# A change to a kernel

A Trainium2 kernel in Tile. Each change is traced through the code before it is run; then its result is given, and at the end why.

## The inputs

From the reference program:

~~~python
D_MODEL = 1024
BATCH = 1
SEQ = 512
DEPTH = 1
MEM_LEN = 256
POOL_WIDTH = D_MODEL // 2
POOL_WINDOWS = (2, 4, 8, 16)
POOL_GROUPS = len(POOL_WINDOWS)
POOL_GROUP_WIDTH = POOL_WIDTH // POOL_GROUPS
DIFF_HEADS = 4
DIFF_HEAD_DIM = 64
DIFF_V_DIM = 2 * DIFF_HEAD_DIM
Q_WIDTH = DIFF_HEADS * 2 * DIFF_HEAD_DIM
ATTN_WIDTH = DIFF_HEADS * DIFF_V_DIM
MIX_WIDTH = POOL_WIDTH + ATTN_WIDTH
IN_PROJ_WIDTH = POOL_WIDTH + 2 * Q_WIDTH + ATTN_WIDTH + MIX_WIDTH
Q_BLOCK = 128
ROPE_THETA = 10000.0
CROSS_HEADS = 4
CROSS_HEAD_DIM = D_MODEL // CROSS_HEADS
D_FF = 4 * D_MODEL
NORM_EPS = 1e-6
NEG_BIG = -1e30
kernel_name = "hybrid_pool_diffattn_gated_block"
_drawn_inputs = setup_inputs
def setup_inputs(seed: int = 0) -> dict:
    key = jax.random.key(seed)
    ks = jax.random.split(key, 24)
    f32 = jnp.float32
    def nrm(k, shape, scale):
        return jax.random.normal(k, shape, f32) * scale
    def gain(k, shape):
        return 1.0 + 0.02 * jax.random.normal(k, shape, f32)
    L = DEPTH
    return {
        "x": jax.random.normal(ks[0], (BATCH, SEQ, D_MODEL), f32),
        "mem": jax.random.normal(ks[1], (BATCH, MEM_LEN, D_MODEL), f32),
        "g_mix": gain(ks[2], (L, D_MODEL)),
        "w_in": nrm(ks[3], (L, D_MODEL, IN_PROJ_WIDTH), D_MODEL ** -0.5),
        "w_pool": nrm(ks[4], (L, POOL_GROUPS, POOL_GROUP_WIDTH, POOL_GROUP_WIDTH), POOL_GROUP_WIDTH ** -0.5),
        "pool_scale": gain(ks[5], (L, POOL_WIDTH)),
        "lambda_q1": nrm(ks[6], (L, DIFF_HEAD_DIM), 0.1),
        "lambda_k1": nrm(ks[7], (L, DIFF_HEAD_DIM), 0.1),
        "lambda_q2": nrm(ks[8], (L, DIFF_HEAD_DIM), 0.1),
        "lambda_k2": nrm(ks[9], (L, DIFF_HEAD_DIM), 0.1),
        "g_subln": gain(ks[10], (L, DIFF_V_DIM)),
        "w_out": nrm(ks[11], (L, MIX_WIDTH, D_MODEL), MIX_WIDTH ** -0.5),
        "g_cross": gain(ks[12], (L, D_MODEL)),
        "g_mem": gain(ks[13], (L, D_MODEL)),
        "w_cq": nrm(ks[14], (L, D_MODEL, D_MODEL), D_MODEL ** -0.5),
        "w_ckv": nrm(ks[15], (L, D_MODEL, 2 * D_MODEL), D_MODEL ** -0.5),
        "w_co": nrm(ks[16], (L, D_MODEL, D_MODEL), D_MODEL ** -0.5),
        "g_mlp": gain(ks[17], (L, D_MODEL)),
        "w_up": nrm(ks[18], (L, D_MODEL, D_FF), D_MODEL ** -0.5),
        "w_down": nrm(ks[19], (L, D_FF, D_MODEL), D_FF ** -0.5),
        "g_final": gain(ks[20], (D_MODEL,)),
    }
def setup_inputs(seed=0):
    import zlib
    import numpy as np
    out = dict(_drawn_inputs(seed))
    spreads = {}
    factors = {'g_mix': 4.334,
     'pool_scale': 8.0,
     'lambda_q1': 6.903,
     'lambda_k2': 8.0,
     'g_subln': 24.222,
     'g_cross': 8.0,
     'g_mem': 8.0,
     'g_mlp': 12.853,
     'g_final': 8.795}
    for name, (base, spread) in spreads.items():
        noise = np.random.default_rng([zlib.crc32(name.encode()), seed]).standard_normal(out[name].shape)
        drawn = base * np.exp(spread * noise) if base else spread * noise
        out[name] = jnp.asarray(drawn.astype(out[name].dtype))
    for name, factor in factors.items():
        out[name] = (out[name] * factor).astype(out[name].dtype)
    return out
~~~

## The kernel

This version passes the check below. Parts that the changes do not touch are left out, as marked.

~~~python
import heapq
import math
from contextlib import ExitStack, nullcontext
import numpy as np
import concourse.bass as bass
import concourse.tile as tile
from concourse import mybir
from concourse._compat import with_exitstack
F32 = mybir.dt.float32
F32R = mybir.dt.float32r
AF = mybir.ActivationFunctionType
ALU = mybir.AluOpType
AX = mybir.AxisListType
P = 128
T = 512
D = 1024
KC = D // P
NT = T // P
M = 256
MT = M // P
FF = 4096
NG = FF // (P * KC)
H = 4
EPS = 1e-6
LAM_INIT = 0.8 - 0.6 * math.exp(-0.3 * 0)
WINDOWS = (2, 4, 8, 16)
PAD = 16
START, SPACE, SOFTMAX, ATTEND, FINISH, POOLING = 20, 6, 15, 3, 6, 23
MEMIN, EARLY, LATE = 16, [4, 5, 6, 0, 1], [2, 7, 3]
WARM = 8
ON_POOL = (1, 3, 5, 7), (1, 3, 5)
STAT1, STATM, TURN = 16, 20, 5
RIGHT_START, RIGHT_SPACE = 12, 10
CO_ORDER = 0, 4, 1, 5, 2, 6, 3, 7
PARTS = "A11", "A12", "A21", "A22"
ORDER = "A11", "A12", "s1", "s2", "s3", "A22", "s4"
CHAIN_ORDER = "A11", "s3", "s2", "A12", "s1", "A22", "s4"
CHAIN_LIST = "A11", "s3", "s1", "s2", "A12", "A22", "s4"
FIRST_ORDER = "A11", "s1", "A12", "s2", "s3", "A22", "s4"
DOWN_ORDER = "A11", "s1", "s2", "A12", "s3", "s4", "A22"
PLAN = "k0 q0 q1 k1 q2 q3 g4 k2 g5 g6 k3 g7 u0 u1 u2 u3 g0 g1 g2 g3"
G_MIX, G_CROSS, G_MEM, G_MLP, PSCALE, GSUB, LAMS = 0, 8, 16, 24, 32, 36, 37
NG_COL = LAMS
NVEC = 4 * 64
COS, SIN, MASK, RCNT = 0, 512, 1024, 1536
NCST = RCNT + 4 * PAD
@with_exitstack
def block_kernel(ctx: ExitStack, tc: tile.TileContext, x0g, xT, memT, wv, wm, wst, wcq, wdn, wckv, wpool, vecs, csts, idn, gfin, out):
    nc = tc.nc
    ctx.enter_context(tc.manual_schedule(engines={mybir.EngineType.PE}))
    pool = ctx.enter_context(tc.tile_pool(name="sb", bufs=1))
    first, early = ExitStack(), ExitStack()
    stage = first.enter_context(tc.tile_pool(name="stage", bufs=1))
    apool = early.enter_context(tc.tile_pool(name="early", bufs=1))
    mid, late = {}, {}
    psum = ctx.enter_context(tc.tile_pool(name="ps", bufs=1, space=bass.MemoryType.PSUM))
    nc.scalar.add_instruction(
        mybir.InstLoadActFuncSet(
            name=nc.get_next_instruction_name(), act_func_set_id=6, ins=[], outs=[],
            engine=mybir.EngineType.Activation,
# ... lines 61 to 63 left out
    def nm(s):
        uid[0] += 1
        return f"{s}_{uid[0]}"
    EARLY_TAGS = ("at", "gate", "padu", "pad", "cst")
    STAGE_TAGS = ("tmp", "ss", "rstd", "rrow", "rscr", "ssm", "mrstd")
    LATE_TAGS = ("tmp", "mraw", "mhl", "sums", "few", "raws")
    MID_TAGS = ("mfac", "mraw")
    def sb(tag, shape, bufs, dt=F32):
        if tag in MID_TAGS and not late:
            return mid["pool"].tile(shape, dt, tag=tag, name=nm(tag), bufs=bufs)
        if tag in STAGE_TAGS and not late:
            return stage.tile(shape, dt, tag=tag, name=nm(tag), bufs=bufs)
        p = apool if tag in EARLY_TAGS else late["pool"] if tag in LATE_TAGS else pool
        return p.tile(shape, dt, tag=tag, name=nm(tag), bufs=bufs)
    def tmp(dt=F32):
        return sb("tmp", [P, T], 3 if late else 10, dt)
    def small(n=1):
        return sb("small", [P, 4], 24)[:, :n]
    def pair(tag, bufs):
        return sb(tag, [P, 2, T], bufs, F32R)
    def ps(tag, bufs):
        return psum.tile([P, T], F32, tag=tag, name=nm(tag), bufs=bufs)
    def acc():
        return ps("acc", 2)
    def f(ap):
        return ap.bitcast(F32)
    V = nc.vector
    G = nc.gpsimd
    WPOOL = ()
    ROPE_E, MERGE_E, MLO_E, ZLO_E = G, G, G, G
    S = nc.scalar
    def mm3(o, lh, ll, rh, rl, start, stop, free=False):
        nc.tensor.matmul(o, lh, rh, start=start, stop=False, skip_group_check=free)
        nc.tensor.matmul(o, lh, rl, start=False, stop=False, skip_group_check=free)
        nc.tensor.matmul(o, ll, rh, start=False, stop=stop, skip_group_check=free)
    def split(hi, lo, src, eng=V):
        S.copy(hi, src)
        eng.tensor_tensor(lo, src, f(hi), op=ALU.subtract)
    home = sb("vx", [P, 608], 1)
    vx = home[:, :NG_COL + T]
    vec = vx[:, :NG_COL]
    cst = sb("cst", [P, NCST], 1)
    FIRST = NG_COL + M
    nc.sync.dma_start(vx[:, :FIRST], x0g[:, :FIRST])
    cos_r = cst[:, COS:COS + T]
    sin_r = cst[:, SIN:SIN + T]
    mask = cst[:, MASK:MASK + T]
    ident = sb("ident", [P, P], 1)
    idle = tmp(mybir.dt.bfloat16)
    V.memset(idle, 0.0)
    warm = ps("acc", 2)
    for j in range(WARM):
        nc.tensor.matmul(warm, idle[:, :P], idle, start=j == 0, stop=j == WARM - 1)
    eps = home[:, 560:561]
    V.memset(eps, EPS)
    one_f = sb("onef", [P, P], 1)
    V.memset(one_f, 1.0)
    ones = sb("ones", [P, P], 1, F32R)
    V.tensor_copy(ones, one_f)
    blocks = []
    def add(src):
        blocks.append(src)
        return len(blocks) - 1
    raw, ready, made = {}, {}, set()
    def fetch(key, src, tag, bufs):
        if key not in raw:
            raw[key] = sb(tag, [P, D], bufs)
            nc.sync.dma_start(raw[key], src)
        return raw[key]
    def part(key, name):
        n = PARTS.index(name)
        if key[0] == "dn":
            return wdn[KC * key[1] + 2 * n + key[3]]
        return (wcq if key[0] == "cq" else wst)[4 * key[1] + n]
    def sibling(key, name):
        return key[:2] + (name,) + key[3:]
    def load(i):
        if i >= len(blocks):
            return
        key = blocks[i]
        if isinstance(key, tuple):
            name, n = key[2], 3 if key[0] == "cq" else 5
            if name in ("s1", "s3"):
                first, then = ("A22", "A21") if name == "s1" else ("A21", "A11")
                if key not in raw:
                    r = fetch(key, part(key, first), "mraw", n)
                    nc.gpsimd.dma_start(r, part(key, then), accum_op=ALU.add)
            elif name in PARTS:
                fetch(key, part(key, name), "mraw" if name == "A11" else "wraw", n if name == "A11" else 3)
        elif i < 2 and i not in raw:
            r = raw[i] = sb("wraw", [P, D], 3)
            nc.sync.dma_start(r[:, :T], blocks[i][:, :T])
            if i == 0:
                nc.sync.dma_start(vx[:, FIRST:], x0g[:, FIRST:])
            load_x(2 * i + 1)
            nc.sync.dma_start(r[:, T:], blocks[i][:, T:])
        else:
            fetch(i, blocks[i], "wraw", 3)
    def combined(key):
        if key[2] in ("s2", "s4"):
            r = raw[sibling(key, "s1")]
            if key[0] != "dn" or key[2] == "s2":
                V.tensor_tensor(r, r, raw[sibling(key, "A11" if key[2] == "s2" else "A12")], op=ALU.add)
            return r
        return raw[key]
    def prep(i):
        if i >= len(blocks) or i in made:
            return
        made.add(i)
        load(i)
        r = combined(blocks[i]) if isinstance(blocks[i], tuple) else raw[i]
        if i >= FIRST_UP and (i - FIRST_UP + 4) % 5 > 2:
            hi = sb("mhl", [P, D], 4, F32R)
            lo = sb("mhl", [P, D], 4, F32R)
        else:
            hi = sb("whi", [P, D], 3, F32R)
            lo = sb("wlo", [P, D], 3, F32R)
        if i == 0:
            V.tensor_copy(hi[:, :T], r[:, :T])
            V.tensor_tensor(lo[:, :T], r[:, :T], f(hi[:, :T]), op=ALU.subtract)
            split(hi[:, T:], lo[:, T:], r[:, T:])
        elif i == 1:
            for c in (slice(T), slice(T, D)):
                split(hi[:, c], lo[:, c], r[:, c])
        else:
            split(hi, lo, r, G if i in WPOOL else V)
        if isinstance(blocks[i], tuple) and blocks[i][0] == "dn" and blocks[i][2] == "s2":
            nc.gpsimd.dma_start(r, part(blocks[i], "A12"), accum_op=ALU.add)
        ready[i] = (hi, lo)
    def weights(i):
        far = 4 if i >= FIRST_UP else 0
        for j in range(i, i + 4 + far):
            if j < FIRST_CQ or (mid if j < FIRST_UP else late):
                load(j)
        for j in range(i, i + 3 + far // 4):
            if j < FIRST_CQ or (mid if j < FIRST_UP else late):
                prep(j)
        return ready.pop(i)
    def rsqrt(dst, ssum, scale, v, l, by=None):
        V.tensor_scalar(v, ssum, scale, EPS, op0=ALU.mult, op1=ALU.add)
        S.activation(l, ssum, AF.Ln, bias=eps, scale=scale)
        S.activation(dst, l, AF.Exp, scale=-0.5)
        S.activation(l, dst, AF.Square)
        V.scalar_tensor_tensor(l, l, -0.5, v, op0=ALU.mult, op1=ALU.mult)
        if by is not None:
            by(dst)
        V.scalar_tensor_tensor(dst, l, 1.5, dst, op0=ALU.add, op1=ALU.mult)
    def split_sq(sq, w, eng=V):
        hi = tmp(F32R)[:, :w]
        lo = tmp(F32R)[:, :w]
        split(hi, lo, sq, eng)
        return hi, lo
    def bcast_sum(o, hi, lo):
        nc.tensor.matmul(o, ones, hi, start=True, stop=False)
        nc.tensor.matmul(o, ones, lo, start=False, stop=True)
    def rstd_full(sp, scratch, w=T):
        o = ps("tr", 2)[:, :w]
        bcast_sum(o, *sp)
        r = sb("rstd", [P, w], 1) if w == T else sb("mrstd", [P, w], 1)[:, :w]
        rsqrt(r, o, 1.0 / D, scratch, tmp()[:, :w])
        return r
    def rstd_rows(sp, n):
        hi, lo = sp
        o = ps("tr", 2)
        for i in range(n):
            c = slice(i * P, (i + 1) * P)
            nc.tensor.matmul(o[:, 2 * i:2 * i + 2], hi[:, c], ones[:, :2], start=True, stop=False)
            nc.tensor.matmul(o[:, 2 * i:2 * i + 2], lo[:, c], ones[:, :2], start=False, stop=True)
        r = sb("rrow", [P, 16], 2)[:, :2 * n]
        rsqrt(r, o[:, :2 * n], 1.0 / D, sb("rscr", [P, 8], 4)[:, :2 * n], sb("rscr", [P, 8], 4)[:, :2 * n])
        return r
    def accumulate(ss, k, src, w=T):
        if k == 0:
            S.activation(ss, src, AF.Square)
        else:
            sq = tmp()[:, :w]
            S.activation(sq, src, AF.Square)
            V.tensor_tensor(ss, ss, sq, op=ALU.add)
    def scaled(hi, lo, src, g):
        S.activation(hi, src, AF.Copy, scale=g)
        V.scalar_tensor_tensor(lo, src, g, f(hi), op0=ALU.mult, op1=ALU.subtract)
    clock = [0]
    due = []
    def after(steps, fn, *args):
        heapq.heappush(due, (clock[0] + steps, uid[0], fn, args))
        uid[0] += 1
    def run_due():
        while due and due[0][0] <= clock[0]:
            _, _, fn, args = heapq.heappop(due)
            fn(*args)
    def tick(n=1):
        for _ in range(n):
            clock[0] += 1
            run_due()
    def flush():
        while due:
            clock[0] = max(clock[0], due[0][0])
            run_due()
    def tile_mm(o, w, rhs, ks=range(KC), first=True, last=True):
        ks = list(ks)
        for n, k in enumerate(ks):
            c = slice(k * P, (k + 1) * P)
            mm3(o, w[0][:, c], w[1][:, c], rhs[k][0], rhs[k][1],
                first and n == 0, last and n == len(ks) - 1)
            tick()
    WU, WQ, WK, WGATE, WOUT, WCO = 0, 4, 8, 12, 20, 28
    base = {"u": WU, "q": WQ, "k": WK, "g": WGATE}
    plan = [(e[0], int(e[1])) for e in
            PLAN.split()]
    where = {}
    for k in range(4):
        where["v", k] = add(wv[k])
    for kind, m in plan:
        where[kind, m] = add(wm[base[kind] + m])
    for m in range(KC):
        where["out", m] = add(wm[WOUT + m])
    for m in range(KC):
        where["mk", m] = add(wckv[m])
    for half in range(2):
        for k in range(4):
            where["mv", half, k] = add(wckv[KC + 4 * half + k])
    FIRST_CQ = len(blocks)
    for n in range(2):
# ... lines 287 to 290 left out
    FIRST_UP = len(blocks)
# ... lines 292 to 298 left out
    def W(*key):
        return weights(where[key])
# ... lines 301 to 303 left out
    st = {}
    def load_x(k):
        xr[k] = tmp()
        nc.sync.dma_start(xr[k], xT[:, k, :])
    def x_in(k):
        pr = pair("xg", 8)
        for c in (slice(M), slice(M, T)) if k == 0 else (slice(T),):
            scaled(pr[:, 0, c], pr[:, 1, c], xr[k][:, c], vec[:, G_MIX + k:G_MIX + k + 1])
        xg[k] = (pr[:, 0, :], pr[:, 1, :])
# ... lines 313 to 328 left out
        lam, lsum, gsub = few[:, :4], few[:, 4:8], few[:, 8:9]
# ... lines 330 to 338 left out
    def v_proj():
        o = [ps("sc", 3), ps("sc", 3), ps("sc", 3), ps("av", 1)]
        tbs = [slice(i * P, (i + 1) * P) for i in range(NT)]
        for b in range(4):
            wh, wl = W("v", b)
            for kk in range(2):
                k = 2 * b + kk
                if k not in xg:
                    x_in(k)
                c = slice(kk * T, (kk + 1) * T)
                for some in (range(2), range(2, NT)) if k == 0 else (range(NT),):
                    for i in some:
                        nc.tensor.matmul(o[i], xg[k][0][:, tbs[i]], wh[:, c], start=k == 0, stop=False)
                    for i in some:
                        nc.tensor.matmul(o[i], xg[k][1][:, tbs[i]], wh[:, c], start=False, stop=False)
                    for i in some:
                        nc.tensor.matmul(o[i], xg[k][0][:, tbs[i]], wl[:, c], start=False, stop=k == KC - 1)
                accumulate(ss, k, xr[k])
        sp = split_sq(ss, T)
        def stats():
            r = rstd_full(sp, ss)
            st["rstd"] = r
            rr = rstd_rows(sp, NT)
            V.tensor_tensor(cos_r, cos_r, r, op=ALU.mult)
            V.tensor_tensor(sin_r, sin_r, r, op=ALU.mult)
            vs = []
            for i in range(NT):
                vh = sb("vr", [P, T], 8, F32R)
                vl = sb("vr", [P, T], 8, F32R)
                scaled(vh, vl, o[i], rr[:, 2 * i:2 * i + 1])
                vs.append((vh, vl))
            st["v"] = vs
            lambdas()
        after(3, stats)
    def qk_proj(which, h):
        o = acc()
        tile_mm(o, W(which, h), xg)
        a, b = tmp(), tmp()
        for j in range(4):
            S.copy(b[32 * (j ^ 1):32 * (j ^ 1) + 32, :], o[32 * j:32 * j + 32, :])
        V.tensor_tensor(a, o, cos_r, op=ALU.mult)
        ROPE_E.tensor_tensor(b, b, sin_r, op=ALU.mult)
        nc.gpsimd.tensor_tensor(a, a, b, op=ALU.add)
        s = pair("s", 6)
        top, bot = slice(0, 64), slice(64, 128)
        S.copy(s[top, 0, :], a[top, :])
        V.tensor_tensor(s[bot, 0, :], a[top, :], f(s[top, 0, :]), op=ALU.subtract)
        S.copy(s[bot, 1, :], a[bot, :])
        V.tensor_tensor(s[top, 1, :], a[bot, :], f(s[bot, 1, :]), op=ALU.subtract)
        st[which, h] = s
        if which == "k":
            z = pair("s", 6)
            nc.sync.dma_start(f(z[top, :, :]), f(s[bot, :, :]))
            nc.sync.dma_start(f(z[bot, :, :]), f(s[top, :, :]))
            st["z", h] = z
    def scores(h, i):
        q, k, z = st["q", h], st["k", h], st["z", h]
        n = P * (i + 1)
        tb = slice(i * P, (i + 1) * P)
        es, sm = [], small(2)
        for c in range(2):
            o = ps("sc", 3)
            nc.tensor.matmul(o[:, :n], q[:, c, tb], k[:, c, :n], start=True, stop=False)
            nc.tensor.matmul(o[:, :n], q[:, c, tb], z[:, c, :n], start=False, stop=True)
            e, mn = tmp(), small()
            with tc.high_priority():
                V.tensor_tensor_reduce(e[:, :n], o[:, :n], mask[:, T - n:], -0.125, 3.0e38,
                                       ALU.add, ALU.min, mn)
                S.activation(e[:, :n], e[:, :n], AF.Exp, bias=mn, scale=-1.0, accum_out=sm[:, c:c + 1])
            es.append(e)
        V.reciprocal(sm, sm)
        V.tensor_tensor(sm[:, 1:2], sm[:, 1:2], st["lam"], op=ALU.mult)
        S.activation(es[1][:, :n], es[1][:, :n], AF.Copy, scale=sm[:, 1:2])
        V.scalar_tensor_tensor(es[0][:, :n], es[0][:, :n], sm[:, 0:1], es[1][:, :n],
                               op0=ALU.mult, op1=ALU.subtract)
        after(SOFTMAX, flip, h, i, es[0])
    def flip(h, i, a):
        if i == 0:
            st["at", h] = (sb("at", [P, NT, T], 2, F32R), sb("at", [P, NT, T], 2, F32R))
        at = st["at", h]
        n = P * (i + 1)
        tr = ps("tr", 2)
        for b in range(i + 1):
            nc.tensor.transpose(tr[:, b * P:(b + 1) * P], a[:, b * P:(b + 1) * P], ident)
        src = tr[:, :n].rearrange("p (b t) -> p b t", t=P)
        split(at[0][:, :i + 1, i * P:(i + 1) * P], at[1][:, :i + 1, i * P:(i + 1) * P], src)
        if i == NT - 1:
            after(ATTEND, attend, h)
    def attend(h):
        at = st["at", h]
        o = ps("av", 1)
        e = slice(h * P, (h + 1) * P)
        for b in range(NT):
            vh, vl = st["v"][b]
            mm3(o[:, b * P:], vh[:, e], vl[:, e], at[0][:, b, b * P:], at[1][:, b, b * P:],
                b == 0, b == NT - 1)
        sq = tmp()
        S.activation(sq, o, AF.Square)
        sp = split_sq(sq, T)
        def finish():
            s = ps("tr", 2)
            bcast_sum(s, *sp)
            y = tmp()
            rsqrt(y, s, 1.0 / P, sq, tmp(),
                  lambda r: V.scalar_tensor_tensor(r, o, st["gsub"], r, op0=ALU.mult, op1=ALU.mult))
            merge(4 + h, y)
        after(FINISH, finish)
    gate, mixed, pooled = {}, {}, {}
    def gate_proj(m):
        o = acc()
        tile_mm(o, W("g", m), xg)
        g = sb("gate", [P, T], 3)
        V.tensor_tensor(g, o, st["rstd"], op=ALU.mult)
        t = tmp()
        S.activation(t, g, AF.Abs)
        S.activation(t, t, AF.Exp, scale=-1.0)
        S.activation(t, t, AF.Ln, bias=one_f[:, 0:1])
        V.scalar_tensor_tensor(g, g, 0.0, t, op0=ALU.min, op1=ALU.subtract)
        S.activation(g, g, AF.Exp)
        gate[m] = g
        if m in pooled:
            merge(m, pooled[m])
    def merge(m, y):
        eng = MERGE_E if m < 4 else V
        eng.tensor_tensor(y, y, gate.pop(m), op=ALU.mult)
        pr = pair("mix", 8)
        split(pr[:, 0, :], pr[:, 1, :], y, MLO_E if m < 4 else V)
        mixed[m] = (pr[:, 0, :], pr[:, 1, :])
    def pool_weights():
        r = sb("wraw", [P, D], 3)[:, :T]
        nc.sync.dma_start(r, wpool)
        p = pair("s", 6)
        split(p[:, 0, :], p[:, 1, :], r)
        st["wp"] = p
    def u_proj(g):
        if g == 0:
            pool_weights()
        w = WINDOWS[g]
        o = acc()
        tile_mm(o, W("u", g), xg)
        u = sb("padu", [P, PAD + T], 2)
        V.memset(u[:, :PAD], 0.0)
        V.tensor_tensor(u[:, PAD:], o, st["rstd"], op=ALU.mult)
        cur, step = u, 1
        while step < w:
            nxt = sb("pad", [P, PAD + T], 2)
            V.memset(nxt[:, :PAD], 0.0)
            nc.gpsimd.tensor_tensor(nxt[:, PAD:], cur[:, PAD:], cur[:, PAD - step:PAD + T - step], op=ALU.add)
            cur, step = nxt, 2 * step
        z = tmp()
        V.scalar_tensor_tensor(z[:, PAD:], cur[:, 2 * PAD:], 1.0 / w, u[:, 2 * PAD:],
                               op0=ALU.mult, op1=ALU.subtract)
        V.tensor_tensor(z[:, :PAD], cur[:, PAD:2 * PAD], cst[:, RCNT + PAD * g:RCNT + PAD * (g + 1)], op=ALU.mult)
        V.tensor_tensor(z[:, :PAD], z[:, :PAD], u[:, PAD:2 * PAD], op=ALU.subtract)
        sp = split_sq(z, T, ZLO_E)
        after(POOLING, pool_mix, g, sp)
    def pool_mix(g, sp):
        y = ps("tr", 2)
        c = slice(g * P, (g + 1) * P)
        mm3(y, st["wp"][:, 0, c], st["wp"][:, 1, c], sp[0], sp[1], True, True)
        if g % 2 == 0:
            st["pooled"] = sb("s", [P, 2, T], 6)
        t = st["pooled"][:, g % 2, :]
        S.activation(t, y, AF.Copy, scale=vec[:, PSCALE + g:PSCALE + g + 1])
        pooled[g] = t
        if g in gate:
            merge(g, t)
    v_proj()
    tiles = {"q": lambda m: qk_proj("q", m), "k": lambda m: qk_proj("k", m), "g": gate_proj, "u": u_proj}
    for n, (kind, m) in enumerate(plan):
        if n == 2:
            for j in range(H * NT):
                after(START + SPACE * j, scores, j // NT, j % NT)
        tiles[kind](m)
    res = {}
    def residual(m, o):
        t = res[m]
        V.tensor_tensor(t, o, t, op=ALU.add)
    def projection(key, rhs, early, late, done, between=None, order=range(KC)):
        held = []
        for m in order[:3]:
            w = W(key, m)
            o = ps("sc", 3)
            tile_mm(o, w, rhs, early, True, False)
            held.append((o, w))
        if between:
            between()
        for m, (o, w) in zip(order, held):
            tile_mm(o, w, rhs, late, False, True)
            done(m, o)
        for m in order[3:]:
# ... lines 530 to 532 left out
    def mem_in():
        mg = {}
        sm = sb("ssm", [P, M], 1)
        for k2 in range(KC // 2):
            t = st["mem"][k2 // 2][:, k2 % 2 * T:(k2 % 2 + 1) * T]
            pr = pair("s", 6)
            for kk in range(2):
                k = 2 * k2 + kk
# ... lines 541 to 545 left out
        sp = split_sq(sm, M)
        def stats():
            st["mrstd"] = rstd_full(sp, sm, M)
            st["mrow"] = rstd_rows(sp, MT)
        after(STATM, stats)
    def mem_k(m):
        o = acc()[:, :M]
        tile_mm(o, W("mk", m), st["mg"])
        t = tmp()[:, :M]
        V.tensor_tensor(t, o, st["mrstd"], op=ALU.mult)
        if m % 2 == 0:
            st["mkp"] = pair("mix", 8)
        p, c = st["mkp"], slice((m % 2) * M, (m % 2 + 1) * M)
        split(p[:, 0, c], p[:, 1, c], t)
        st["mk", m] = (p[:, 0, c], p[:, 1, c])
# ... lines 561 to 576 left out
    A, B = slice(0, M), slice(M, T)
    class Right(dict):
        def __init__(self, col, tag, bufs, tag2, bufs2):
            super().__init__((n, {}) for n in ("B11", "T1", "B21", "B22", "T2", "T3", "T4"))
            self.col, self.pair, self.pair2 = col, (tag, bufs), (tag2, bufs2)
            self.kept, self.both, self.half, self.rest = {}, {}, None, []
        def parts(self, name, k, pr, c):
            self[name][k] = (pr[:, 0, c], pr[:, 1, c])
        def gain(self, m):
            return vec[:, self.col + m:self.col + m + 1]
        def add(self, m):
            k, t, g = m % 4, res[m], self.gain(m)
            pr = pair(*self.pair)
            if late:
                if m < 4:
                    self.both[k] = sb("raws", [P, 2, T], 4)
                x = self.both[k][:, 0, :] if m < 4 else tmp()
            else:
                x = tmp()
            if m < 4:
                S.activation(x, t, AF.Copy, scale=g)
                V.tensor_tensor(x[:, B], x[:, A], x[:, B], op=ALU.subtract)
                self.kept[k] = x[:, B]
                split(pr[:, 0, :], pr[:, 1, :], x)
                self.parts("B11", k, pr, A)
                self.parts("T1", k, pr, B)
                return
            S.activation(x, t, AF.Copy, scale=g)
            b12 = (self.both[k][:, 0, :] if late else tmp())[:, :M]
            S.activation(b12, res[k][:, B], AF.Copy, scale=self.gain(k))
            y = self.both[k][:, 1, :] if late else tmp()
            V.scalar_tensor_tensor(y[:, A], x[:, B], -1.0, self.kept[k], op0=ALU.mult, op1=ALU.subtract)
            V.tensor_tensor(y[:, B], x[:, B], b12, op=ALU.subtract)
            p2 = pair(*self.pair2)
            split(p2[:, 0, :], p2[:, 1, :], y)
            self.parts("T2", k, p2, A)
            self.parts("T3", k, p2, B)
            self.parts("B21", k, pr, A)
            self.parts("B22", k, pr, B)
            if m < KC - 1:
                self.finish(k, x, y, pr)
            else:
                self.rest.append((k, x, y, pr))
        def finish(self, k, x, y, pr):
            split(pr[:, 0, :], pr[:, 1, :], x)
            V.scalar_tensor_tensor(y[:, A], y[:, A], -1.0, x[:, A], op0=ALU.mult, op1=ALU.subtract)
            if k % 2 == 0:
                self.half = pair(*self.pair2)
            c = slice(k % 2 * M, k % 2 * M + M)
            split(self.half[:, 0, c], self.half[:, 1, c], y[:, A])
            self.parts("T4", k, self.half, c)
        def last(self):
            for r in self.rest:
                self.finish(*r)
    ss1 = sb("ss", [P, T], 1)
    rcross = Right(G_CROSS, "xg", 8, "mfac", 6)
    def done_out(m, o):
        residual(m, o)
        accumulate(ss1, m, res[m])
    middle = ExitStack()
    def settle():
        flush()
        sb("edge", [P, 48], 1)
        early.close()
        mid["pool"] = middle.enter_context(tc.tile_pool(name="mid", bufs=1))
        for m in range(KC):
            res[m] = sb("vr", [P, T], 8)
            nc.sync.dma_start(res[m], xT[:, m, :])
        st["mem"] = [sb("mraw", [P, D], 3) for _ in range(2)]
        for j, t in enumerate(st["mem"]):
            nc.sync.dma_start(t, memT[:, 4 * j:4 * j + 4, :])
        after(MEMIN, mem_in)
    projection("out", mixed, EARLY, LATE, done_out, settle)
    sp1 = split_sq(ss1, T)
    def stats1():
        r = rstd_rows(sp1, NT)
        st["r1"] = [r[:, 2 * i:2 * i + 1] for i in range(NT)]
        V.tensor_scalar(r, r, 1.0 / 16.0, None, op0=ALU.mult)
    after(STAT1, stats1)
    cross_o = {}
    def cross_scores(h, tag, bufs):
        es = []
        for j in range(NT // 2):
            o = ps(tag, bufs)
            for b in range(2):
                i = 2 * j + b
                tb = slice(i * P, (i + 1) * P)
                for c in range(2):
                    q, k = st["cq", 2 * h + c], st["mk", 2 * h + c]
                    mm3(o[:, b * M:(b + 1) * M], q[0][:, tb], q[1][:, tb], k[0], k[1], c == 0, c == 1)
            mx, sm = small(2), small(2)
            V.tensor_reduce(mx, o.rearrange("p (b m) -> p b m", b=2), axis=AX.X, op=ALU.max, negate=True)
            e = tmp()
            for b in range(2):
# ... lines 671 to 682 left out
            tr = ps("tr", 2)
# ... lines 684 to 708 left out
    mem_v(1)
    def seven(key, n, order, factors, finish, bank={}, homes={}):
        u, five = dict(homes), None
        def plus(new, o, old):
            if new not in u:
                u[new] = tmp()
            V.tensor_tensor(u[new], o, u[old], op=ALU.add)
# ... lines 716 to 744 left out
    def two(t):
        return t.rearrange("p (j t) -> p j t", j=2)
    RIGHT = {"A11": "B11", "s2": "T2", "s1": "T1", "s3": "T3", "A12": "B21", "A22": "T4", "s4": "B22"}
    def block_product(w, rhs, o, onto=False):
        for i in range(2):
            for k in range(4):
                e = slice((4 * i + k) * P, (4 * i + k + 1) * P)
                mm3(o[:, i * M:(i + 1) * M], w[0][:, e], w[1][:, e], *rhs[k],
                    not onto and i == 0 and k == 0, i == 1 and k == 3, True)
                if k % 2:
                    tick()
    def quads(tag, bufs, store, j0):
        x, y = ((pair(tag, bufs), pair(tag, bufs)) for _ in range(2))
        for i in range(2):
            store(j0 + i, (x[0][:, i, :], x[1][:, i, :]))
            store(j0 + 2 + i, (y[0][:, i, :], y[1][:, i, :]))
        return {c: (q[0][:, :, h], q[1][:, :, h])
                for c, q, h in (("11", x, A), ("12", x, B), ("21", y, A), ("22", y, B))}
    def cross_query(n):
        def store(m, p):
            st["cq", m] = p
        q = quads("s", 6, store, 4 * n)
        def finish(c, t, sign):
            hi, lo = q[c]
            t = two(t)
            if sign > 0:
                split(hi, lo, t)
            else:
                S.activation(hi, t, AF.Copy, scale=sign)
                V.scalar_tensor_tensor(lo, t, sign, f(hi), op0=ALU.mult, op1=ALU.subtract)
# ... lines 775 to 791 left out
    def done_co(m, o):
        with tc.high_priority() if m in CO_ORDER[-2:] else nullcontext():
            residual(m, o)
            right.add(m)
        if m == KC - 1:
            right.last()
    def renew():
        flush()
        middle.close()
        first.close()
        late["pool"] = ctx.enter_context(tc.tile_pool(name="late", bufs=1))
# ... lines 803 to 805 left out
    def square_sum(t, i, col):
        S.activation(tmp(), rows[t, i], AF.Square, accum_out=sums[:, col:col + 1])
    def turn(i, t):
        o = ps("tr", 2) if t % 2 else acc()
# ... lines 810 to 823 left out
    def gather(t, i, o, c=slice(T), minus=False):
        y, o, n = rows[t, i][:, c], o[:, c], (6 if minus else 2) * NT + t
        V.scalar_tensor_tensor(y, o, sums[:, n:n + 1], y, op0=ALU.mult, op1=ALU.add)
    gf = []
    few = {}
    def begin_norm(t, c):
        few[t] = sb("few", [P, 8], 4)
        V.tensor_scalar(few[t][:, 0:1], c, 1.0 / D, EPS, op0=ALU.mult, op1=ALU.add)
    def norm(t, c, by):
        x, v, l, r = (few[t][:, j:j + 1] for j in range(4))
        V.scalar_tensor_tensor(v, c, by, x, op0=ALU.mult, op1=ALU.add)
        S.activation(l, v, AF.Ln)
        S.activation(r, l, AF.Exp, scale=-0.5)
    def refine(t):
        _, v, l, r = (few[t][:, j:j + 1] for j in range(4))
        V.tensor_tensor(l, r, r, op=ALU.mult)
        V.scalar_tensor_tensor(l, l, -0.5, v, op0=ALU.mult, op1=ALU.mult)
        V.scalar_tensor_tensor(r, l, 1.5, r, op0=ALU.add, op1=ALU.mult)
    def scale(t, i, y, eng, queue=nc.sync):
        r = few[t][:, 3:4]
        if eng is S:
            S.activation(y, y, AF.Copy, scale=r)
        else:
            V.tensor_scalar(y, y, r, None, op0=ALU.mult)
        queue.dma_start(out[t * P:(t + 1) * P, i * T:(i + 1) * T], y)
    def chained(key, n, factors, finish, u, seven):
        x, y, w = ps("sc", 3), own[n % 2], ps("sc", 3)
        for name in CHAIN_ORDER:
# ... lines 852 to 869 left out
    def up_set(n, done):
        one, both = sb("raws", [P, 2, T], 4), sb("raws", [P, 2, T], 4)
        home = {"11": one[:, 0, :], "21": one[:, 1, :], "12": both[:, 0, :], "22": both[:, 1, :]}
        def finish(c, t, sign):
            S.activation(home[c], t, AF.Relu, scale=sign)
            S.activation(home[c], home[c], AF.Square)
            if c == "21":
                done("1", one)
            elif c == "12":
                done("2", both)
# ... lines 880 to 888 left out
    def flat(t):
        return t.rearrange("p a t -> p (a t)")
    def factor(fac, name, t):
        hi, lo = (flat(pair("xg", 8)) for _ in range(2))
        split(hi, lo, flat(t))
        fac[name] = hi, lo
    def down_part(o, f, t, b, wt, first, h=slice(0, T)):
        for kk in range(2):
            e = slice(kk * T + h.start, kk * T + h.stop)
            c = slice((2 * b + kk) * M + t * P, (2 * b + kk) * M + (t + 1) * P)
            mm3(o[:, h], f[0][:, c], f[1][:, c], wt[0][:, e], wt[1][:, e], first and b + kk == 0, b + kk == 2, True)
        if h.start == 0:
            tick()
    ADDS = {"s1": ("22",), "s2": ("12",), "A12": ("11",), "s3": ("22",), "s4": ("12",), "A22": ("21",)}
    def begin(t, i):
        begin_norm(t, col(3 * NT + 2 * t + i))
    def early_step(t, i):
        square_sum(t, i, 3 * NT + 2 * t + i)
        if not i:
            begin(t, i)
        G.tensor_tensor(rows[t, i], rows[t, i], gf[0][:, i * T:(i + 1) * T], op=ALU.mult)
    def col(n):
        return sums[:, n:n + 1]
    def onto(t, c, o, to):
        V.scalar_tensor_tensor(to[:, c], rows[t, 1][:, c], col(NT + t), o[:, c], op0=ALU.mult, op1=ALU.add)
    def finale(fac, z, apart):
# ... lines 915 to 917 left out
        byd = 1.0 / D
        def squares(src, c, n):
            S.activation(junk[:, c], src, AF.Square, accum_out=col(n))
        def product(z_, name, f, t, o, ws, cs):
            for b in range(2):
                if len(ws) == b:
                    ws.append(W("dn", NG - 1, name, b))
            for c in cs:
                for b in range(2):
                    down_part(o, f, t, b, ws[b], z_, c)
# ... lines 928 to 971 left out
        x, z = ([ps(tag, n) for _ in range(2)] for tag, n in (("tr", 2), ("sc", 3)))
# ... lines 973 to 984 left out
                apart = ps("tr", 2)
# ... lines 986 to 1010 left out
    for g in range(NG):
        fac, raws = {}, {}
        def even(c, t):
            raws["1" + c] = t
            if c == "1":
                factor(fac, "B11", t)
            else:
                V.tensor_tensor(raws["11"], raws["11"], t, op=ALU.subtract)
                factor(fac, "T1", raws["11"])
        def odd(c, t):
            raws["2" + c] = t
            if c == "1":
                factor(fac, "B21", t)
            else:
                with tc.high_priority():
                    V.scalar_tensor_tensor(raws["11"], t, -1.0, raws["11"], op0=ALU.mult, op1=ALU.subtract)
                    factor(fac, "T2", raws["11"])
        up_set(2 * g, even)
        up_set(2 * g + 1, odd)
        if g == NG - 1:
            gf.append(flat(sb("mix", [P, 2, T], 8)))
            nc.sync.dma_start(gf[0], gfin)
        down(g, fac, raws)
    flush()
def _mtiles(w):
    k, n = w.shape
    return w.reshape(k // P, P, n // P, P).transpose(2, 1, 0, 3).reshape(n // P, P, k)
def _ntiles(w):
    k, n = w.shape
    return (w.reshape(k // (2 * P), 2, P, n // T, T).transpose(3, 0, 2, 1, 4)
            .reshape(-1, P, 2 * T))
def _constants():
    c = np.zeros((P, NCST), np.float32)
    e = -np.arange(0, 64, 2, dtype=np.float32) / np.float32(64)
    inv = (10000.0 ** e.astype(np.float64)).astype(np.float32)
    ang = np.arange(T, dtype=np.float32)[:, None] * inv[None, :]
    cos, sin = np.cos(ang).T, np.sin(ang).T
    for j in range(4):
        c[32 * j:32 * j + 32, COS:COS + T] = cos
        c[32 * j:32 * j + 32, SIN:SIN + T] = sin if j % 2 else -sin
    q, k = np.arange(P)[:, None], np.arange(P)[None, :]
    c[:, MASK + T - P:MASK + T] = np.where(k > q, np.float32(-1e30), np.float32(0))
    for g, w in enumerate(WINDOWS):
        cnt = np.minimum(np.arange(PAD) + 1, w).astype(np.float32)
        c[:, RCNT + PAD * g:RCNT + PAD * (g + 1)] = np.float32(1) / cnt
    return c
def _layout(i):
    w_in = i["w_in"][0]
    col = lambda a: a.reshape(-1, P).T
    wm = np.concatenate(
        [_mtiles(w_in[:, :1536]), _mtiles(w_in[:, 2048:]), _mtiles(i["w_out"][0]),
         _mtiles(i["w_co"][0])])
    wst = (i["w_up"][0].reshape(2, 4, P, NG, 2, 2, 2, P).transpose(3, 4, 5, 0, 2, 6, 1, 7)
           .reshape(NG * 8, P, D))
    wcq = (i["w_cq"][0].reshape(2, 4, P, 2, 2, 2, P).transpose(3, 4, 0, 2, 5, 1, 6)
           .reshape(8, P, D))
    wdn = (i["w_down"][0].reshape(NG, 4, 2, P, 2, T).transpose(0, 4, 1, 3, 2, 5)
           .reshape(NG * KC, P, D))
    wckv = np.concatenate([_mtiles(i["w_ckv"][0][:, :D]), _ntiles(i["w_ckv"][0][:, D:])])
    lams = np.concatenate([i[n][0] for n in ("lambda_q1", "lambda_k1", "lambda_q2", "lambda_k2")])
    xT = i["x"][0].reshape(T, KC, P).transpose(2, 1, 0)
    gains = [col(i[n]) for n in ("g_mix", "g_cross", "g_mem", "g_mlp", "pool_scale", "g_subln")]
    return {
        "x0g": np.concatenate(gains + [xT[:, 0, :]], axis=1),
        "xT": xT,
        "memT": i["mem"][0].reshape(M, KC, P).transpose(2, 1, 0),
        "wv": _ntiles(w_in[:, 1536:2048]),
        "wm": wm,
        "wst": wst,
        "wcq": wcq,
        "wdn": wdn,
        "wckv": wckv,
        "wpool": i["w_pool"][0].transpose(1, 0, 2).reshape(P, T),
        "vecs": np.broadcast_to(lams, (P, NVEC)),
        "csts": _constants(),
        "idn": np.eye(P, dtype=np.float32),
        "gfin": np.broadcast_to(i["g_final"], (P, D)),
    }
def kernel(**inputs):
# ... lines 1090 to 1094 left out
    args = [nc.dram_tensor(n, a.shape, mybir.dt.from_np(a.dtype), kind="ExternalInput").ap()
            for n, a in arrays.items()]
    args.append(nc.dram_tensor("out", (T, D), F32, kind="ExternalOutput").ap())
# ... lines 1098 to 1102 left out
~~~

## The check

Each version is built for the chip and then run in the instruction-level simulator with its race detector on. The run must end, and the outputs must be finite and agree with the reference within bounds. A version can fail by a data race, a semaphore race, a deadlock, NaN or inf, wrong values, a read of memory that it has not written, or a refusal by the build. The simulator fills memory that was never written with NaN and refuses most reads of bytes that still belong to an earlier tile. Tile gives a tile its slot at its first write; tiles of one tag take their slots in the order in which the code first writes them, while other ready work may be reordered; a deadlock over slots is found when the kernel is built.

## Change 1, to the kernel above

~~~diff
--- before.py
+++ after.py
@@ -26,6 +26,7 @@
 WINDOWS = (2, 4, 8, 16)
 PAD = 16
 START, SPACE, SOFTMAX, ATTEND, FINISH, POOLING = 20, 6, 15, 3, 6, 23
+PREP, ROTATED, SUMMED = 2, 7, 2
 MEMIN, EARLY, LATE = 16, [4, 5, 6, 0, 1], [2, 7, 3]
 WARM = 8
 ON_POOL = (1, 3, 5, 7), (1, 3, 5)
@@ -90,7 +91,7 @@
     V = nc.vector
     G = nc.gpsimd
     WPOOL = ()
-    ROPE_E, MERGE_E, MLO_E, ZLO_E = G, G, G, G
+    MERGE_E, MLO_E, ZLO_E = G, G, G
     S = nc.scalar
     def mm3(o, lh, ll, rh, rl, start, stop, free=False):
         nc.tensor.matmul(o, lh, rh, start=start, stop=False, skip_group_check=free)
@@ -98,6 +99,10 @@
         nc.tensor.matmul(o, ll, rh, start=False, stop=stop, skip_group_check=free)
     def split(hi, lo, src, eng=V):
         S.copy(hi, src)
+        eng.tensor_tensor(lo, src, f(hi), op=ALU.subtract)
+    def parts_of(hi, lo, src, wait, eng=V):
+        S.copy(hi, src)
+        yield wait
         eng.tensor_tensor(lo, src, f(hi), op=ALU.subtract)
     home = sb("vx", [P, 608], 1)
     vx = home[:, :NG_COL + T]
@@ -124,6 +129,7 @@
     def add(src):
         blocks.append(src)
         return len(blocks) - 1
+    limit = [1000]
     raw, ready, made = {}, {}, set()
     def fetch(key, src, tag, bufs):
         if key not in raw:
@@ -185,6 +191,8 @@
         elif i == 1:
             for c in (slice(T), slice(T, D)):
                 split(hi[:, c], lo[:, c], r[:, c])
+        elif 4 <= i < 4 + len(plan):
+            chain(parts_of(hi, lo, r, PREP))
         else:
             split(hi, lo, r, G if i in WPOOL else V)
         if isinstance(blocks[i], tuple) and blocks[i][0] == "dn" and blocks[i][2] == "s2":
@@ -195,7 +203,7 @@
         for j in range(i, i + 4 + far):
             if j < FIRST_CQ or (mid if j < FIRST_UP else late):
                 load(j)
-        for j in range(i, i + 3 + far // 4):
+        for j in range(i, min(i + 3 + far // 4, limit[-1])):
             if j < FIRST_CQ or (mid if j < FIRST_UP else late):
                 prep(j)
         return ready.pop(i)
@@ -251,6 +259,10 @@
         while due and due[0][0] <= clock[0]:
             _, _, fn, args = heapq.heappop(due)
             fn(*args)
+    def chain(steps):
+        n = next(steps, None)
+        if n is not None:
+            after(n, chain, steps)
     def tick(n=1):
         for _ in range(n):
             clock[0] += 1
@@ -373,19 +385,22 @@
     def qk_proj(which, h):
         o = acc()
         tile_mm(o, W(which, h), xg)
+        chain(rotate(which, h, o))
+    def rotate(which, h, o):
         a, b = tmp(), tmp()
-        for j in range(4):
-            S.copy(b[32 * (j ^ 1):32 * (j ^ 1) + 32, :], o[32 * j:32 * j + 32, :])
+        V.tensor_tensor(b, o, sin_r, op=ALU.mult)
         V.tensor_tensor(a, o, cos_r, op=ALU.mult)
-        ROPE_E.tensor_tensor(b, b, sin_r, op=ALU.mult)
-        nc.gpsimd.tensor_tensor(a, a, b, op=ALU.add)
+        for j in range(2):
+            nc.gpsimd.dma_start(a[j::2, :], b[1 - j::2, :], accum_op=ALU.add)
+        yield ROTATED
         s = pair("s", 6)
+        st[which, h] = s
         top, bot = slice(0, 64), slice(64, 128)
         S.copy(s[top, 0, :], a[top, :])
+        S.copy(s[bot, 1, :], a[bot, :])
+        yield 1
         V.tensor_tensor(s[bot, 0, :], a[top, :], f(s[top, 0, :]), op=ALU.subtract)
-        S.copy(s[bot, 1, :], a[bot, :])
         V.tensor_tensor(s[top, 1, :], a[bot, :], f(s[bot, 1, :]), op=ALU.subtract)
-        st[which, h] = s
         if which == "k":
             z = pair("s", 6)
             nc.sync.dma_start(f(z[top, :, :]), f(s[bot, :, :]))
@@ -395,35 +410,39 @@
         q, k, z = st["q", h], st["k", h], st["z", h]
         n = P * (i + 1)
         tb = slice(i * P, (i + 1) * P)
-        es, sm = [], small(2)
+        e2, mn, sm = sb("mix", [P, 2, T], 8), [], small(2)
+        es = [e2[:, c, :n] for c in range(2)]
         for c in range(2):
             o = ps("sc", 3)
             nc.tensor.matmul(o[:, :n], q[:, c, tb], k[:, c, :n], start=True, stop=False)
             nc.tensor.matmul(o[:, :n], q[:, c, tb], z[:, c, :n], start=False, stop=True)
-            e, mn = tmp(), small()
-            with tc.high_priority():
-                V.tensor_tensor_reduce(e[:, :n], o[:, :n], mask[:, T - n:], -0.125, 3.0e38,
-                                       ALU.add, ALU.min, mn)
-                S.activation(e[:, :n], e[:, :n], AF.Exp, bias=mn, scale=-1.0, accum_out=sm[:, c:c + 1])
-            es.append(e)
+            mn.append(small())
+            V.tensor_tensor_reduce(es[c], o[:, :n], mask[:, T - n:], -0.125, 3.0e38, ALU.add, ALU.min, mn[c])
+        yield 1
+        for c in range(2):
+            S.activation(es[c], es[c], AF.Exp, bias=mn[c], scale=-1.0, accum_out=sm[:, c:c + 1])
+        yield SUMMED
         V.reciprocal(sm, sm)
         V.tensor_tensor(sm[:, 1:2], sm[:, 1:2], st["lam"], op=ALU.mult)
-        S.activation(es[1][:, :n], es[1][:, :n], AF.Copy, scale=sm[:, 1:2])
-        V.scalar_tensor_tensor(es[0][:, :n], es[0][:, :n], sm[:, 0:1], es[1][:, :n],
-                               op0=ALU.mult, op1=ALU.subtract)
-        after(SOFTMAX, flip, h, i, es[0])
-    def flip(h, i, a):
+        yield 1
+        S.activation(es[1], es[1], AF.Copy, scale=sm[:, 1:2])
+        yield 1
+        V.scalar_tensor_tensor(es[0], es[0], sm[:, 0:1], es[1], op0=ALU.mult, op1=ALU.subtract)
+        yield SOFTMAX - SUMMED - 3
         if i == 0:
             st["at", h] = (sb("at", [P, NT, T], 2, F32R), sb("at", [P, NT, T], 2, F32R))
         at = st["at", h]
-        n = P * (i + 1)
         tr = ps("tr", 2)
         for b in range(i + 1):
-            nc.tensor.transpose(tr[:, b * P:(b + 1) * P], a[:, b * P:(b + 1) * P], ident)
+            nc.tensor.transpose(tr[:, b * P:(b + 1) * P], es[0][:, b * P:(b + 1) * P], ident)
         src = tr[:, :n].rearrange("p (b t) -> p b t", t=P)
-        split(at[0][:, :i + 1, i * P:(i + 1) * P], at[1][:, :i + 1, i * P:(i + 1) * P], src)
+        hi, lo = (x[:, :i + 1, i * P:(i + 1) * P] for x in at)
+        S.copy(hi, src)
+        yield 1
+        V.tensor_tensor(lo, src, f(hi), op=ALU.subtract)
         if i == NT - 1:
-            after(ATTEND, attend, h)
+            yield ATTEND - 1
+            yield from attend(h)
     def attend(h):
         at = st["at", h]
         o = ps("av", 1)
@@ -432,50 +451,70 @@
             vh, vl = st["v"][b]
             mm3(o[:, b * P:], vh[:, e], vl[:, e], at[0][:, b, b * P:], at[1][:, b, b * P:],
                 b == 0, b == NT - 1)
-        sq = tmp()
+        sq, hi, lo = tmp(), tmp(F32R), tmp(F32R)
         S.activation(sq, o, AF.Square)
-        sp = split_sq(sq, T)
-        def finish():
-            s = ps("tr", 2)
-            bcast_sum(s, *sp)
-            y = tmp()
-            rsqrt(y, s, 1.0 / P, sq, tmp(),
-                  lambda r: V.scalar_tensor_tensor(r, o, st["gsub"], r, op0=ALU.mult, op1=ALU.mult))
-            merge(4 + h, y)
-        after(FINISH, finish)
+        S.copy(hi, sq)
+        yield 2
+        V.tensor_tensor(lo, sq, f(hi), op=ALU.subtract)
+        yield FINISH - 2
+        s = ps("tr", 2)
+        bcast_sum(s, hi, lo)
+        y, l = tmp(), tmp()
+        V.tensor_scalar(sq, s, 1.0 / P, EPS, op0=ALU.mult, op1=ALU.add)
+        S.activation(l, s, AF.Ln, bias=eps, scale=1.0 / P)
+        S.activation(y, l, AF.Exp, scale=-0.5)
+        S.activation(l, y, AF.Square)
+        yield 2
+        V.scalar_tensor_tensor(l, l, -0.5, sq, op0=ALU.mult, op1=ALU.mult)
+        V.scalar_tensor_tensor(y, o, st["gsub"], y, op0=ALU.mult, op1=ALU.mult)
+        V.scalar_tensor_tensor(y, l, 1.5, y, op0=ALU.add, op1=ALU.mult)
+        yield 1
+        yield from merge(4 + h, y)
     gate, mixed, pooled = {}, {}, {}
     def gate_proj(m):
         o = acc()
         tile_mm(o, W("g", m), xg)
-        g = sb("gate", [P, T], 3)
+        chain(gating(m, o))
+    def gating(m, o):
+        g, t = sb("gate", [P, T], 3), tmp()
         V.tensor_tensor(g, o, st["rstd"], op=ALU.mult)
-        t = tmp()
+        yield 1
         S.activation(t, g, AF.Abs)
         S.activation(t, t, AF.Exp, scale=-1.0)
         S.activation(t, t, AF.Ln, bias=one_f[:, 0:1])
+        yield 2
         V.scalar_tensor_tensor(g, g, 0.0, t, op0=ALU.min, op1=ALU.subtract)
+        yield 1
         S.activation(g, g, AF.Exp)
         gate[m] = g
         if m in pooled:
-            merge(m, pooled[m])
+            yield 1
+            yield from merge(m, pooled[m])
     def merge(m, y):
         eng = MERGE_E if m < 4 else V
         eng.tensor_tensor(y, y, gate.pop(m), op=ALU.mult)
+        yield 2 if m < 4 else 1
         pr = pair("mix", 8)
-        split(pr[:, 0, :], pr[:, 1, :], y, MLO_E if m < 4 else V)
-        mixed[m] = (pr[:, 0, :], pr[:, 1, :])
+        hi, lo = pr[:, 0, :], pr[:, 1, :]
+        S.copy(hi, y)
+        yield 1
+        (MLO_E if m < 4 else V).tensor_tensor(lo, y, f(hi), op=ALU.subtract)
+        mixed[m] = (hi, lo)
     def pool_weights():
         r = sb("wraw", [P, D], 3)[:, :T]
         nc.sync.dma_start(r, wpool)
         p = pair("s", 6)
-        split(p[:, 0, :], p[:, 1, :], r)
         st["wp"] = p
+        yield 5
+        yield from parts_of(p[:, 0, :], p[:, 1, :], r, 1)
     def u_proj(g):
         if g == 0:
-            pool_weights()
-        w = WINDOWS[g]
+            chain(pool_weights())
         o = acc()
         tile_mm(o, W("u", g), xg)
+        chain(pooling(g, o))
+    def pooling(g, o):
+        w = WINDOWS[g]
         u = sb("padu", [P, PAD + T], 2)
         V.memset(u[:, :PAD], 0.0)
         V.tensor_tensor(u[:, PAD:], o, st["rstd"], op=ALU.mult)
@@ -485,30 +524,39 @@
             V.memset(nxt[:, :PAD], 0.0)
             nc.gpsimd.tensor_tensor(nxt[:, PAD:], cur[:, PAD:], cur[:, PAD - step:PAD + T - step], op=ALU.add)
             cur, step = nxt, 2 * step
+            yield 2
         z = tmp()
         V.scalar_tensor_tensor(z[:, PAD:], cur[:, 2 * PAD:], 1.0 / w, u[:, 2 * PAD:],
                                op0=ALU.mult, op1=ALU.subtract)
         V.tensor_tensor(z[:, :PAD], cur[:, PAD:2 * PAD], cst[:, RCNT + PAD * g:RCNT + PAD * (g + 1)], op=ALU.mult)
         V.tensor_tensor(z[:, :PAD], z[:, :PAD], u[:, PAD:2 * PAD], op=ALU.subtract)
-        sp = split_sq(z, T, ZLO_E)
-        after(POOLING, pool_mix, g, sp)
-    def pool_mix(g, sp):
+        yield 1
+        hi, lo = tmp(F32R), tmp(F32R)
+        S.copy(hi, z)
+        yield 1
+        ZLO_E.tensor_tensor(lo, z, f(hi), op=ALU.subtract)
+        yield POOLING - 2 - 2 * (g + 1)
         y = ps("tr", 2)
         c = slice(g * P, (g + 1) * P)
-        mm3(y, st["wp"][:, 0, c], st["wp"][:, 1, c], sp[0], sp[1], True, True)
+        mm3(y, st["wp"][:, 0, c], st["wp"][:, 1, c], hi, lo, True, True)
         if g % 2 == 0:
             st["pooled"] = sb("s", [P, 2, T], 6)
         t = st["pooled"][:, g % 2, :]
         S.activation(t, y, AF.Copy, scale=vec[:, PSCALE + g:PSCALE + g + 1])
         pooled[g] = t
         if g in gate:
-            merge(g, t)
+            yield 1
+            yield from merge(g, t)
     v_proj()
+    e = mybir.EngineType
+    ordered = ExitStack()
+    ordered.enter_context(tc.manual_schedule(engines={e.PE, e.DVE, e.Activation, e.Pool}))
+    limit.append(where["out", 3])
     tiles = {"q": lambda m: qk_proj("q", m), "k": lambda m: qk_proj("k", m), "g": gate_proj, "u": u_proj}
     for n, (kind, m) in enumerate(plan):
         if n == 2:
             for j in range(H * NT):
-                after(START + SPACE * j, scores, j // NT, j % NT)
+                after(START + SPACE * j, lambda j: chain(scores(j // NT, j % NT)), j)
         tiles[kind](m)
     res = {}
     def residual(m, o):
@@ -636,6 +684,10 @@
     middle = ExitStack()
     def settle():
         flush()
+        ordered.close()
+        limit.pop()
+        for m in range(3, 5):
+            prep(where["out", m])
         sb("edge", [P, 48], 1)
         early.close()
         mid["pool"] = middle.enter_context(tc.tile_pool(name="mid", bufs=1))
@@ -1045,9 +1097,9 @@
     inv = (10000.0 ** e.astype(np.float64)).astype(np.float32)
     ang = np.arange(T, dtype=np.float32)[:, None] * inv[None, :]
     cos, sin = np.cos(ang).T, np.sin(ang).T
-    for j in range(4):
-        c[32 * j:32 * j + 32, COS:COS + T] = cos
-        c[32 * j:32 * j + 32, SIN:SIN + T] = sin if j % 2 else -sin
+    for j in range(2):
+        c[j::2, COS:COS + T] = np.tile(cos, (2, 1))
+        c[j::2, SIN:SIN + T] = np.tile(-sin if j else sin, (2, 1))
     q, k = np.arange(P)[:, None], np.arange(P)[None, :]
     c[:, MASK + T - P:MASK + T] = np.where(k > q, np.float32(-1e30), np.float32(0))
     for g, w in enumerate(WINDOWS):
@@ -1057,8 +1109,9 @@
 def _layout(i):
     w_in = i["w_in"][0]
     col = lambda a: a.reshape(-1, P).T
+    qk = w_in[:, 512:1536].reshape(D, 16, 2, 32).swapaxes(2, 3).reshape(D, 1024)
     wm = np.concatenate(
-        [_mtiles(w_in[:, :1536]), _mtiles(w_in[:, 2048:]), _mtiles(i["w_out"][0]),
+        [_mtiles(w_in[:, :512]), _mtiles(qk), _mtiles(w_in[:, 2048:]), _mtiles(i["w_out"][0]),
          _mtiles(i["w_co"][0])])
     wst = (i["w_up"][0].reshape(2, 4, P, NG, 2, 2, 2, P).transpose(3, 4, 5, 0, 2, 6, 1, 7)
            .reshape(NG * 8, P, D))
~~~

### Trace

1. Hunks in order.
- Constants `PREP, ROTATED, SUMMED = 2, 7, 2`; `ROPE_E` removed.
- `parts_of`, `chain`: deferred issue through `after`. `limit` caps `prep`. Blocks 4 to 23 ("whi", "wlo", 3 slots each) get `lo` two ticks late.
- `rotate`: the four partition copies go; `b = o*sin_r`, `a = o*cos_r`, two GpSimd accumulate DMAs `a[j::2, :] += b[1 - j::2, :]`; `s` ("s", 6) is made 7 ticks later, `z` one tick after that.
- `scores` absorbs `flip`; exponentials move from "tmp" to `e2` on tag "mix" (8 slots); PSUM "sc", "tr".
- `attend`, `gating`, `merge`, `pool_weights`, `pooling` become generators; tags "tmp", "gate", "mix", "s", "pad", "padu", PSUM "av", "tr", "acc".
- `ordered`: manual schedule for PE, DVE, ACT, Pool; `limit.append(where["out", 3])`, which is 27.
- `settle`: closes `ordered`, pops `limit`, preps blocks 27 and 28.
- `_constants`, `_layout`: interleaved rotary layout.

2. Rotary values. `reshape(D, 16, 2, 32).swapaxes(2, 3)` puts old column 64g+32h+f at 64g+2f+h. Partition p has frequency (p//2) mod 32, which `np.tile(cos, (2, 1))` into `c[j::2]` supplies. SIN is +sin on even partitions, −sin on odd. For j=0, even a receives odd b: x1·cos − x2·sin. For j=1, odd a receives even b: x2·cos + x1·sin. The old code had −sin on blocks 0 and 2 against swapped data, the same result. q and k share the permutation, and the 64-partition halves stay whole, so scores are unchanged. `base` offsets hold: 4 + 8 tiles precede the gates.

3. The new DMAs. Accumulate must issue from GpSimd, and it does; both sides are SBUF float32, no cast. `a[j::2, :]` has shape [64, 512] with step 2 in dim 0. The Trainium skill, "DMA: Bandwidth & Descriptors", warns of partition steps in non-leading dims; here the step is in dim 0. On a step of 2 in dim 0 for a DMA the Trainium skill does not say. The two DMAs write partitions 0,2,…,126 and 1,3,…,127 of `a`: disjoint bytes, each named once, `b` only read. All readers of `a` come after both in trace order, on the same tile. Legality of the step stays open as a build risk.

4. Deferred `lo` of weights. `weights(i)` preps i..i+2; each `tile_mm` ticks 8 times. `v_proj` does not tick: `W("v", 2)` preps block 4 and `W("v", 3)` block 5 at clock 0, with `lo` due at clock 2. Then `qk_proj("k", 0)` calls `W("k", 0)`, block 4, popping `(hi, lo)` at clock 0. In `tile_mm`, k=0 calls `mm3(o, w[0][:, c], w[1][:, c], ...)` before the first `tick()`. Its third matmul is `nc.tensor.matmul(o, ll, rh, ...)`, with `ll = lo[:, 0:128]`. Who wrote `lo` by then? `chain(parts_of(hi, lo, r, PREP))` ran only `S.copy(hi, src)`, then `yield wait` scheduled the rest with `after(2, chain, steps)`. The block index: `where["v", k]` takes 0 to 3, plan entry "k0" takes 4, and `4 <= i < 4 + len(plan)` includes it.

5. Is block 4 prepped earlier with ticks between? `W("v", 0)`: calls `prep` for 0, 1, 2. `W("v", 1)`: 3. `W("v", 2)`: range(2, 5), so 4. `W("v", 3)`: 5. The printed `v_proj` body holds `x_in`, matmuls, `accumulate`, `split_sq` and `after(3, stats)`; `after` only pushes on the heap. `x_in` is printed and calls `pair` and `scaled`. No `tick`, `run_due` or `flush` runs there. Lines 313 to 338 (`lambdas` and neighbours) are left out; `lambdas()` is called from `stats`, due at clock 3. The plan loop then starts with n=0, `tiles["k"](0)`. The clock is 0 at the first `mm3`.

6. Trips of `tile_mm` for block 4:
- k=0, clock 0: reads `lo[:, 0:128]`; tick to 1, nothing due.
- k=1, clock 1: reads `lo[:, 128:256]`; tick to 2, `run_due` issues `eng.tensor_tensor(lo, src, f(hi), op=ALU.subtract)` for blocks 4, 5 and 6.
- k=2 to 7: reads follow the write.
Two matmuls read a "wlo" tile before any instruction has written it. In trace order the subtract comes after them, so it is a write after those reads, not their producer. A tile takes its slot at first write, so at k=0 this tile has none; any slot of the three "wlo" slots holds an earlier block's `lo` (blocks 1, 2, 3), owned by an earlier tile.

7. Check on step 6: could the clock have advanced before `v_proj`? It does not matter: `after` is relative to `clock[0]`, and the prep and the first read have no tick between them. Do later blocks suffer? Block 6 is prepped at clock 0 and used at 16; block 5 is used at 8; block 23 is prepped 16 ticks ahead. Only block 4, columns 0 to 255, is hit.

8. How the failure shows. The builder's handling of a read from a tile with no earlier writer is not printed; it may refuse or stall at scheduling. By the printed lines the access is a read of unwritten or foreign bytes, on every schedule.

9. Timing of `st` keys. Plan: k0 ends at 8, q0 at 16; `s` for q0 at 23; `z` for k0 at 16. Scores start at 16+20+6j: j=0 at 36, j=4 (h=1) at 60 with k1 ending 32; j=8 at 84, k2 ends 64, `z` at 72; j=12 at 108, k3 ends 88, `z` at 96. All are defined in time. `attend(0)`: j=3 at 54, +15 = 69, +1+2 = 72; merge near 81; g4 ends 56, gate set at 60. h=3: merge near 153, g7 ends 96. `gate.pop` finds its key.

10. Slots. "gate" (3): g4 is released near 81, g5 made at 72, g6 at 80, g7 at 96; three live at most. "mix": `e2` lives 16 ticks with spacing 6, about three live, beside four merged pairs by 155; merges for m<4 begin after g0 at 136+5, when the last `e2` (to 142) remains. Within 8. "s": six live at clock 47 (k0, z0, q0, q1, k1, z1); q2 at 55 waits for q0's last read at 54; q3 at 55 as well. Correcting: q2 ends 40, its `s` at 47, k1 `s` at 39, z1 at 40, so q2 is the seventh tile at 47, while h=0 is read until 54. Its ACT copy blocks ACT until score matmuls at 48 and 54 finish; those at 54 need "sc" slots freed by DVE reduces only. With ACT in fixed order, weight `S.copy(hi, ...)` and the `at` copies queue behind; PE matmuls up to 54 use weights prepped at 40 or earlier, transposes at 51 need Exp issued at 37 and a copy at 40. DVE at 48 holds the q2 subtract, ahead of the reduce at 48. Matmuls at 54 need two "sc" slots, while the pair from 48 is unreduced, leaving one. A slot cycle at build time is therefore possible if the manual order is strict.

11. Weighing. The unwritten `lo` of block 4 is certain from printed lines and comes first in program order. The cycle of step 10 is found at build, ahead of any simulation, and rests on `manual_schedule` fixing DVE, ACT and PE in issue order. The cycle in full: DVE subtract at 48 needs `s` of q2; that slot needs k0, z0 or q0 released; all three are read by the c=1 matmuls at 54; those need an "sc" slot held since 48; its reduce sits on DVE behind the subtract, since `rotate` resumes from a push at 47 but `scores` j=2 was pushed at 16 with a lower uid, so at clock 48 `scores` runs first and its reduces precede the subtract. The cycle is open there; the matmuls at 54 find slots, and step 10's suspicion closes. The forecast is the early read of "wlo", with a build refusal as the alternative form.

Verdict before the run: it reads memory that it has not written, or goes out of bounds (chance of passing: 7 in 100).

### Result

The version read memory that it had not written, or went out of bounds.

~~~text
RuntimeError: Attempt to read data for sbuf tensor wlo_42_219 (id: 42) accessed memory that's potentially conflicting with
  - wlo_29_137 (line 78, id: 29)
~~~

## Trying a fix

Steps 4 to 6 found this: `wlo_42_219` is block 4's `lo`, read at clocks 0 and 1 before its write. Counting tiles back 13 makes `wlo_29_137` block 1's `lo`, not yet displaced. Block 4 needs its whole split at prep; the other deferred blocks have ticks enough.

~~~diff
--- before.py
+++ after.py
@@ -192,5 +192,5 @@
             for c in (slice(T), slice(T, D)):
                 split(hi[:, c], lo[:, c], r[:, c])
-        elif 4 <= i < 4 + len(plan):
+        elif 4 < i < 4 + len(plan):
             chain(parts_of(hi, lo, r, PREP))
         else:
~~~

Block 4 falls to the plain `split`, so its `lo` is written before `W("k", 0)` returns. Blocks 5 and 6 are written at clock 2 and read from 8 and 16. The main risk is a hidden slot cycle under the fixed engine order: "s" is full at clocks 47 and 101, and "tmp" reaches ten tiles near 126. By the count each wait ends in reduces and matmuls, so a pass is likelier. Chance of passing: 77 in 100.

The patched version passed the check.

The pass confirms that writing block 4's `lo` before `W("k", 0)` returns removes the early read, and it bears out the forecast that no slot cycle over "s" or "tmp" stops the build; the patched version was not run on a chip. The patch cures the fault and gives up only the two-tick deferral of block 4's subtract. By the printed ticks no other deferred `lo` is read too soon. That `wlo_29_137` is block 1's `lo` rests partly on left-out lines, since the loads of `xr[2]` and `xr[4]` to `xr[7]`, which also take tile numbers, are not printed; the cause does not depend on it.

## Why change 1 failed

The rule comes from the code: a deferred write must be issued before the first read, since dependencies follow trace order. The original kernel's `split` wrote `lo` at once, within `prep`, so no count of ticks could come between the copy to `hi` and the write of `lo`. A chip would be harmed too: the two early matmuls would multiply stale bytes as the low weight part, with an error of unmeasured size (not run).

The trace in hindsight. Steps 4 to 6 decided it. Step 10 holds the false words: "`e2` lives 16 ticks" and "(to 142)" should be 15 ticks (1+2+1+1+10) and 126+15 = 141; "q2 at 55" is 47, corrected in place; "the q2 subtract, ahead of the reduce at 48" is reversed, as step 11 corrected, and "the pair from 48 is unreduced, leaving one" falls with it. Step 5 rested partly on left-out lines. The result settles step 8: the build accepted the read and the simulator refused it. The patched version keeps step 3's partition-step DMAs and step 10's seventh "s" tile, so neither stops the build or the simulator; the DMAs on a chip are not run.

To carry over. When a write is deferred through a software tick queue, count the ticks between scheduling and the first read for each affected buffer, starting with those prepared in a stretch of code that does not tick.
